# A change to a kernel

A Trainium2 kernel in Tile for eight cores. Each change is traced through the code before it is run; then its result is given, and at the end why.

## The inputs

From the reference program:

~~~python
D_MODEL = 2048
BATCH = 1
SEQ = 256
DEPTH = 1
CHUNK = 64
N_META = 16
CONV_WIDTH = D_MODEL // 2
CONV_GROUPS = 8
CONV_KERNEL = 31
HEAD_DIM = 128
N_DELTA_HEADS = (D_MODEL // 2) // HEAD_DIM
DELTA_WIDTH = N_DELTA_HEADS * HEAD_DIM
SHORT_CONV = 4
MIX_WIDTH = CONV_WIDTH + DELTA_WIDTH
N_GROUPS = 4
EXPERTS_PER_GROUP = 8
N_EXPERTS = N_GROUPS * EXPERTS_PER_GROUP
TOP_K = 2
D_EXPERT = 512
EPS = 1e-6
IN_COLS = 2 * CONV_WIDTH + 4 * DELTA_WIDTH + 2 * N_DELTA_HEADS
kernel_name = 'hybrid_conformer_deltanet_hmoe'
_drawn_inputs = setup_float32
def setup_float32(seed: int = 0) -> dict:
    key = jax.random.key(0)
    ks = jax.random.split(key, 24)
    f32 = jnp.float32
    def nrm(k, shape, scale):
        return jax.random.normal(k, shape, f32) * scale
    dt = jnp.exp(jax.random.uniform(ks[9], (DEPTH, N_DELTA_HEADS), f32, math.log(1e-3), math.log(1e-1)))
    return {
        'x': nrm(ks[0], (BATCH, SEQ, D_MODEL), 1.0),
        'meta': nrm(ks[1], (N_META, D_MODEL), 1.0),
        'attn_norm': 1.0 + nrm(ks[2], (DEPTH, D_MODEL), 0.02),
        'w_in': nrm(ks[3], (DEPTH, D_MODEL, IN_COLS), D_MODEL ** -0.5),
        'conv_dw_w': nrm(ks[4], (DEPTH, CONV_KERNEL, CONV_WIDTH), CONV_KERNEL ** -0.5),
        'conv_dw_b': nrm(ks[5], (DEPTH, CONV_WIDTH), 0.02),
        'conv_ln_g': 1.0 + nrm(ks[6], (DEPTH, CONV_WIDTH), 0.02),
        'conv_ln_b': nrm(ks[7], (DEPTH, CONV_WIDTH), 0.02),
        'short_conv_w': nrm(ks[8], (DEPTH, SHORT_CONV, 3 * DELTA_WIDTH), SHORT_CONV ** -0.5),
        'a_log': jnp.log(jax.random.uniform(ks[10], (DEPTH, N_DELTA_HEADS), f32, 1.0, 16.0)),
        'dt_bias': dt + jnp.log(-jnp.expm1(-dt)),
        'delta_norm_g': 1.0 + nrm(ks[11], (DEPTH, HEAD_DIM), 0.02),
        'w_out': nrm(ks[12], (DEPTH, MIX_WIDTH, D_MODEL), MIX_WIDTH ** -0.5),
        'ffn_norm': 1.0 + nrm(ks[13], (DEPTH, D_MODEL), 0.02),
        'w_group': nrm(ks[14], (DEPTH, D_MODEL, N_GROUPS), D_MODEL ** -0.5),
        'b_group': nrm(ks[15], (DEPTH, N_GROUPS), 0.01),
        'w_router': nrm(ks[16], (DEPTH, D_MODEL, N_EXPERTS), D_MODEL ** -0.5),
        'b_router': nrm(ks[17], (DEPTH, N_EXPERTS), 0.01),
        'w_gate': nrm(ks[18], (DEPTH, N_EXPERTS, D_MODEL, D_EXPERT), D_MODEL ** -0.5),
        'w_up': nrm(ks[19], (DEPTH, N_EXPERTS, D_MODEL, D_EXPERT), D_MODEL ** -0.5),
        'w_down': nrm(ks[20], (DEPTH, N_EXPERTS, D_EXPERT, D_MODEL), D_EXPERT ** -0.5),
        'final_norm': 1.0 + nrm(ks[21], (D_MODEL,), 0.02),
    }
def setup_float32(seed=0):
    import zlib
    import numpy as np
    out = dict(_drawn_inputs(seed))
    spreads = {}
    factors = {'attn_norm': 3.403,
     'conv_ln_g': 12.531,
     'conv_ln_b': 24.536,
     'delta_norm_g': 3.714,
     'ffn_norm': 2.875,
     'b_group': 177.141,
     'b_router': 5.294,
     'final_norm': 21.144,
     'conv_dw_b': 3.368}
    for name, (base, spread) in spreads.items():
        noise = np.random.default_rng([zlib.crc32(name.encode()), seed]).standard_normal(out[name].shape)
        drawn = base * np.exp(spread * noise) if base else spread * noise
        out[name] = jnp.asarray(drawn.astype(out[name].dtype))
    for name, factor in factors.items():
        out[name] = (out[name] * factor).astype(out[name].dtype)
    return out
def setup_inputs():
    return {k: jnp.asarray(v).astype(jnp.bfloat16) for k, v in setup_float32(0).items()}
~~~

## The kernel

This version passes the check below. Parts that the changes do not touch are left out, as marked.

~~~python
import numpy as np
import ml_dtypes
from concourse import mybir
import concourse.bass as bass
F32 = mybir.dt.float32
F16 = mybir.dt.float16
BF16 = mybir.dt.bfloat16
I32 = mybir.dt.int32
U32 = mybir.dt.uint32
ACT = mybir.ActivationFunctionType
ALU = mybir.AluOpType
AX = mybir.AxisListType
ALL8 = [list(range(8))]
S8 = ("core_a", "core_b", "hbm")
EPS = 1e-6
C = 128
NSL = 4 * C
NOSYNC = mybir.DependencyInfo(mybir.DependencyClass.NoSync, mybir.DependencyReason.DATA)
SYNC = mybir.DependencyInfo(mybir.DependencyClass.Sync, mybir.DependencyReason.DATA)
def input_shard_spec():
    return {
        "w_gate": (None, S8, None, None),
# ... lines 23 to 34 left out
def kernel(tc, ins, outs):
# ... lines 36 to 39 left out
    pid_act = nc.scalar.partition_id()
    pid_dve = nc.vector.partition_id()
    def bc(ap, shape):
        return ap.broadcast_to(shape)
    ptab = nc.inline_tensor((4.0 * np.arange(8)).astype(np.float32).reshape(8, 1), name="pidtab")
    cst = tc.alloc_tile_pool(name="cst", bufs=1)
    wpool = tc.alloc_tile_pool(name="wpool", bufs=7)
    late = tc.alloc_tile_pool(name="late", bufs=1)
    ptp = tc.alloc_tile_pool(name="ptp", bufs=2, space=bass.MemoryType.PSUM)
    pmm = tc.alloc_tile_pool(name="pmm", bufs=4, space=bass.MemoryType.PSUM)
    pbk = tc.alloc_tile_pool(name="pbk", bufs=2, space=bass.MemoryType.PSUM)
    mx = tc.alloc_tile_pool(name="mx", bufs=1)
    def ps(shape, dt=F32, name="mm"):
        return pmm.tile(shape, dt, tag="mm", name=name)
    def pst_(shape, dt=F32, name="tp"):
        return ptp.tile(shape, dt, tag="tp", name=name)
    def slot16(name):
        return wpool.tile([128, 8192], BF16, tag="ws", name=name)
# ... lines 58 to 63 left out
    junkm = sC[0:16, 6144:8192]
    uh = sD[:, 0:4352].bitcast(F16).rearrange("p (j t) -> p j t", j=16)
    dsc = sD[:, 4352:5888].rearrange("p (k c) -> p k c", k=12)
    ul = sE[:, 0:4352].bitcast(F16).rearrange("p (j t) -> p j t", j=16)
# ... lines 68 to 70 left out
    R_AN, R_SC = 0, 16
    R_FN, R_CW, R_CB, R_LG, R_LB, R_NG, R_FS = 28, 44, 75, 76, 77, 78, 79
    NV = 81
    vecA = mx.tile([28, 128], BF16, name="vecA")
    vecB = mx.tile([53, 128], BF16, name="vecB")
    sy.dma_start(out=xm, in_=ins["meta"][:, :])
    s.dma_start(out=vecA[0:16, :], in_=ins["attn_norm"][0].rearrange("(j p) -> j p", p=128))
    for q in range(3):
        s.dma_start(out=vecA[16 + 4 * q:20 + 4 * q, :],
                    in_=ins["short_conv_w"][0, :, bass.ds(pid_act * 128 + 1024 * q, 128)])
    sy.dma_start(out=xt[:, 0, :], in_=ins["x"][0, 0:128, :])
    sy.dma_start(out=xt[:, 1, :], in_=ins["x"][0, 128:256, :])
    wbd = mx.tile([128, 16, 16], BF16, name="wbd")
    with nc.allow_non_contiguous_dma(reason="gate columns"):
        sy.dma_start(out=wbd[:], in_=ins["w_in"][0, :, 6144:6160].rearrange("(j p) c -> p j c", p=128))
    adt = cst.tile([128, 2], BF16, name="adt")
    GA, GB, Q, K, V, Z = range(6)
    def load_seg(sg):
        sy.dma_start(out=win[sg],
                     in_=ins["w_in"][0, :, bass.ds(pid_sp * 128 + 1024 * sg, 128)].rearrange("(j p) c -> p j c", p=128))
    load_seg(K)
    sy.dma_start(out=adt[:, 0:1], in_=ins["a_log"][0].partition_broadcast(128))
    sy.dma_start(out=adt[:, 1:2], in_=ins["dt_bias"][0].partition_broadcast(128))
    sy.dma_start(out=vecB[16:47, :], in_=ins["conv_dw_w"][0])
    sy.dma_start(out=vecB[47:48, :], in_=ins["conv_dw_b"][:, :])
    sy.dma_start(out=vecB[48:49, :], in_=ins["conv_ln_g"][:, :])
    sy.dma_start(out=vecB[49:50, :], in_=ins["conv_ln_b"][:, :])
    sy.dma_start(out=vecB[50:51, :], in_=ins["delta_norm_g"][:, :])
    sy.dma_start(out=vecB[0:16, :], in_=ins["ffn_norm"][0].rearrange("(j p) -> j p", p=128))
    sy.dma_start(out=vecB[51:53, :],
                 in_=ins["ffn_norm"][0, bass.ds(pid_sp * 256, 256)].rearrange("(j p) -> j p", p=128))
    for sg in [GB, GA, V, Q, Z]:
        load_seg(sg)
    pid4 = cst.tile([128, 1], F32, name="pid4")
    sy.dma_start(out=pid4[:], in_=ptab[bass.ds(pid_sp, 1), 0].partition_broadcast(128))
    wo = late.tile([128, 16, 256], BF16, tag="b8a", name="wo")
    wor = ins["w_out"][0].rearrange("(k p) d -> p k d", p=128)
    sy.dma_start(out=wo[:, 8:16, :], in_=wor[:, 8:16, :])
    sy.dma_start(out=wo[:, 0:8, :], in_=wor[:, 0:8, :])
    xres = late.tile([128, 2, 256], BF16, name="xres")
    sy.dma_start(out=xres[:], in_=ins["x"][0, :, bass.ds(pid_sp * 256, 256)].rearrange("(b p) d -> p b d", p=128))
    wrb = late.tile([128, 2, 36], BF16, name="wrb")
    sy.dma_start(out=wrb[:, :, 0:4], in_=ins["w_group"][0].rearrange("(j p) c -> p j c", p=128))
    sy.dma_start(out=wrb[:, :, 4:36], in_=ins["w_router"][0].rearrange("(j p) c -> p j c", p=128))
    biasb = late.tile([128, 36], BF16, name="biasb")
# ... lines 116 to 118 left out
    def wload(out_, in_):
        d = sy.dma_start(out=out_, in_=in_)
        if len(chain) >= 3:
            tc.add_manual_dep(d.ins, chain[-3], SYNC, reason="bounded prefetch")
        chain.append(d.ins.name)
    def load_gu(name, e):
        w = slot16(f"{name}{e}")[:].rearrange("p (j f) -> p j f", j=16)
        for h in range(4):
            wload(w[:, 4 * h:4 * h + 4, :], ins[name][0, e, 512 * h:512 * h + 512, :].rearrange("(j p) f -> p j f", p=128))
        return w
    def load_dn(n):
        w = slot16(f"wd{n}")[:].rearrange("p (e j f) -> p e j f", e=4, j=4)
        for e in range(4):
            wload(w[:, e], ins["w_down"][0, e, :, 512 * n:512 * n + 512].rearrange("(j p) f -> p j f", p=128))
        return w
    WG, WU = [None] * 4, [None] * 4
# ... lines 135 to 137 left out
    def inorder(r):
        if last_pe[0] is not None:
            tc.add_manual_dep(r.ins, last_pe[0], NOSYNC, reason="PE order")
        last_pe[0] = r.ins.name
        return r
    def mm(out_, lhsT, rhs, start=True, stop=True):
        return inorder(pe.matmul(out_, lhsT=lhsT, rhs=rhs, start=start, stop=stop))
    def tr(out_, in_, ident):
        return inorder(pe.transpose(out_, in_, ident))
    def psb(shape, dt=F32, name="bk"):
        return pbk.tile(shape, dt, tag="bk", name=name)
    onef = cst.tile([128, 128], F32, name="onef")
    g.memset(onef[:], 1.0)
    idf = cst.tile([128, 128], F32, name="idf")
    idb = cst.tile([128, 128], BF16, name="idb")
    id16 = cst.tile([128, 128], F16, name="id16")
    for t_ in (idb, idf, id16):
        g.affine_select(out=t_[:], in_=onef[:], pattern=[[-1, 128]], compare_op=ALU.is_equal, fill=0.0, base=0, channel_multiplier=1)
    upf = cst.tile([128, 128], F32, name="upf")
    g.affine_select(out=upf[:], in_=onef[:], pattern=[[1, 128]], compare_op=ALU.is_ge, fill=0.0, base=0, channel_multiplier=-1)
    zf = mx.tile([128, 128], F32, tag="zt", bufs=1, name="zf")
    g.memset(zf[:], 0.0)
    neg = mx.tile([128, 128], F32, name="neg")
    g.affine_select(out=neg[:], in_=zf[:], pattern=[[1, 128]], compare_op=ALU.is_ge, fill=-1e30, base=0, channel_multiplier=-1)
    pos = mx.tile([128, 128], F32, name="pos")
    g.affine_select(out=pos[:], in_=zf[:], pattern=[[-1, 128]], compare_op=ALU.is_ge, fill=1e30, base=-1, channel_multiplier=1)
    bd = {b: mx.tile([128, 128], F16, name=f"bd{b}") for b in (16, 32, 64)}
    sel_tmp = mx.tile([128, 128], F32, tag="zt", bufs=1, name="sel_tmp")
# ... lines 166 to 171 left out
    bdsu = mx.tile([128, 128], F32, name="bdsu")
# ... lines 173 to 175 left out
    DM = {}
    for b, hi, lo in ((32, bd[32], bd[16]), (64, bd[64], bd[32])):
        DM[b] = mx.tile([128, 128], F16, name=f"dm{b}")
        g.tensor_tensor(out=DM[b][:], in0=lo[:], in1=hi[:], op=ALU.subtract)
    DM[128] = mx.tile([128, 128], F16, name="dm128")
    g.tensor_scalar(out=DM[128][:], in0=bd[64][:], scalar1=-1.0, scalar2=None, op0=ALU.add)
    nbd16 = mx.tile([128, 128], F16, name="nbd16")
    g.tensor_scalar(out=nbd16[:], in0=bd[16][:], scalar1=-1.0, scalar2=None, op0=ALU.mult)
    onem = cst.tile([128, 128], F32, name="onem")
    v.memset(onem[:], 1.0 / 128.0)
    oneb = cst.tile([128, 128], BF16, name="oneb")
    v.memset(oneb[:], 1.0)
    mhalf = cst.tile([128, 272], F32, name="mhalf")
    v.memset(mhalf[:], -0.5)
    def rsq(dst, src, scale, eps, shape, nm):
        x = cst.tile(shape, F32, name=nm + "x")
        v.tensor_scalar(out=x[:], in0=src, scalar1=scale, scalar2=eps, op0=ALU.mult, op1=ALU.add)
        g.tensor_tensor(out=dst, in0=x[:], in1=mhalf[:, 0:shape[1]], op=ALU.pow)
    def rsq_wide(dst, p, eps):
        v.tensor_scalar(out=dst, in0=p, scalar1=eps, scalar2=None, op0=ALU.add)
        g.tensor_tensor(out=dst, in0=dst, in1=mhalf[:, 0:dst.shape[1]], op=ALU.pow)
    s.preload_act_table_set("exp_and_others")
    ss = mx.tile([128, 3], F32, name="ss")
    v.memset(ss[:, 0:1], 0.0)
    s.activation(out=junkm, in_=xm, func=ACT.Square, accum_out=ss[0:16, 0:1])
    for b in range(2):
        v.tensor_tensor_reduce(out=junk[:, b, :], in0=xt[:, b, :], in1=xt[:, b, :], scale=1.0, scalar=0.0,
                               op0=ALU.mult, op1=ALU.add, accum_out=ss[:, 1 + b:2 + b])
    vc = cst.tile([128, NV], F32, name="vc")
    pvA = psb([128, 28], BF16, name="pvA")
    tr(pvA[:], vecA[:], idb[0:28, 0:28])
    s.activation(out=vc[:, 0:28], in_=pvA[:], func=ACT.Copy)
    for k in (4, 5, 6, 7, 0, 1, 2, 3, 8, 9, 10, 11):
        g.tensor_scalar(out=dsc[:, k, :], in0=idb[:], scalar1=vc[:, R_SC + k:R_SC + k + 1], scalar2=None, op0=ALU.mult)
    pts = []
    for q in range(6):
        nj = 3 if q < 5 else 1
        pt = (ps if q < 4 else pst_)([128, 3, 272], BF16, name=f"pt{q}")
        for jj in range(nj):
            j = 3 * q + jj
            for b in range(2):
                tr(pt[:, jj, 16 + 128 * b:144 + 128 * b], xt[:, b, 128 * j:128 * j + 128], idb[:])
            tr(pt[:, jj, 0:16], xm[:, 128 * j:128 * j + 128], idb[0:16, 0:16])
            s.activation(out=uh[:, j, :], in_=pt[:, jj, :], func=ACT.Copy, scale=vc[:, j:j + 1])
            pts.append(pt[:, jj, :])
    rc = mx.tile([128, 3], F32, name="rc")
    rsq(rc[:], ss[:], 1.0 / 2048, EPS, [128, 3], "r1")
    dr = mx.tile([128, 272], F32, tag="w1", bufs=1, name="dr")
    v.tensor_scalar(out=dr[:, 0:16], in0=idf[:, 0:16], scalar1=rc[:, 0:1], scalar2=None, op0=ALU.mult)
    for b in range(2):
        v.tensor_scalar(out=dr[:, 16 + 128 * b:144 + 128 * b], in0=idf[:], scalar1=rc[:, b + 1:b + 2], scalar2=None, op0=ALU.mult)
    OFF = [0, 16, 144]
    pbd = psb([128, 3, 16], name="pbd")
    for b in range(3):
        for j in range(16):
            mm(pbd[:, b, :], uh[:, j, OFF[b]:OFF[b] + 128], wbd[:, j, :], start=(j == 0), stop=(j == 15))
    def inproj(sg, two, p):
        for j in range(16):
            yield lambda j=j: mm(p[:], win[sg][:, j, :], uh[:, j, :], start=(j == 0), stop=(j == 15 and not two))
        if two:
            for j in range(16):
                yield lambda j=j: mm(p[:], win[sg][:, j, :], ul[:, j, :], start=False, stop=(j == 15))
    def run(it):
        for f in it:
            f()
    pK = psb([128, 272], name="pinK")
    run(inproj(K, False, pK))
    prb = pst_([128, 272], name="prb")
    mm(prb[:], onef[:], dr[:])
    rB = xE[:, 0:272]
    s.activation(out=rB[:], in_=prb[:], func=ACT.Copy)
    bg = mx.tile([128, 3, 16], F32, name="bg")
    v.tensor_tensor(out=bg[:], in0=pbd[:], in1=bc(rc[:].unsqueeze(2), [128, 3, 16]), op=ALU.mult)
    adf = mx.tile([128, 2], F32, name="adf")
    v.tensor_copy(adf[:], adt[:])
    bdt = mx.tile([128, 2, 3], F32, name="bdt")
    v.tensor_copy(bdt[:, 1, :], bg[:, :, bass.ds(pid_dve + 8, 1)].rearrange("p b c -> p (b c)"))
    v.tensor_copy(bdt[:, 0, :], bg[:, :, bass.ds(pid_dve, 1)].rearrange("p b c -> p (b c)"))
    m16 = mx.tile([128, 1], F32, name="m16")
    g.tensor_copy(m16[:], bd[16][:, 0:1])
    nega = mx.tile([128, 1], F32, name="nega")
    s.activation(out=nega[:], in_=adf[:, 0:1], func=ACT.Exp)
    t1 = mx.tile([128, 3], F32, name="t1")
    s.activation(out=t1[:], in_=bdt[:, 1, :], func=ACT.Abs, bias=adf[:, 1:2])
    t2 = mx.tile([128, 3], F32, name="t2")
    s.activation(out=t2[:], in_=t1[:], func=ACT.Exp, scale=-1.0)
    beta = mx.tile([128, 3], F32, name="beta")
    s.activation(out=beta[:], in_=bdt[:, 0, :], func=ACT.Tanh, scale=0.5)
    t3 = mx.tile([128, 3], F32, name="t3")
    s.activation(out=t3[:], in_=t2[:], func=ACT.Ln, bias=1.0)
    gl = mx.tile([128, 3], F32, name="gl")
    v.tensor_scalar(out=gl[:], in0=bdt[:, 1, :], scalar1=adf[:, 1:2], scalar2=0.0, op0=ALU.add, op1=ALU.max)
    v.tensor_tensor(out=gl[:], in0=gl[:], in1=t3[:], op=ALU.add)
    v.tensor_scalar(out=gl[:], in0=gl[:], scalar1=nega[:], scalar2=-1.0, op0=ALU.mult, op1=ALU.mult)
    v.tensor_scalar(out=gl[:, 0:1], in0=gl[:, 0:1], scalar1=m16[:], scalar2=None, op0=ALU.mult)
    v.tensor_scalar(out=beta[:], in0=beta[:], scalar1=0.5, scalar2=0.5, op0=ALU.mult, op1=ALU.add)
    v.tensor_scalar(out=beta[:, 0:1], in0=beta[:, 0:1], scalar1=m16[:], scalar2=None, op0=ALU.mult)
    def short_pp(p, qi):
        pp = mx.tile([128, 275], F16, name=f"pp{qi}")
        g.memset(pp[:, 0:3], 0.0)
        v.tensor_tensor(out=pp[:, 3:275], in0=p[:], in1=rB[:], op=ALU.mult)
        return pp
    def short_conv(c, pp, qi):
        for k in range(4):
            yield lambda k=k: mm(c[:], dsc[:, 4 * qi + k, :], pp[:, k:k + 272], start=(k == 0), stop=(k == 3))
    def short_silu(c, qi):
        th = mx.tile([128, 272], F32, tag="th", bufs=2, name=f"th{qi}")
        s.activation(out=th[:], in_=c[:], func=ACT.Tanh, scale=0.5)
        y = mx.tile([128, 272], F16, name=f"y{qi}")
        v.scalar_tensor_tensor(out=y[:], in0=th[:], scalar=1.0, in1=c[:], op0=ALU.add, op1=ALU.mult)
        return y
    NPE = 17
    T_PE = list(range(0, NPE))
    T_DV = list(range(NPE, 25))
    T_PO = list(range(25, 31))
    res = {}
    def ul_part(j0, j1):
        for j in range(j0, j1):
            v.scalar_tensor_tensor(out=ul[:, j, :], in0=pts[j], scalar=vc[:, j:j + 1], in1=uh[:, j, :], op0=ALU.mult, op1=ALU.subtract)
    def bulk_gen():
        pB = psb([128, 272], name="pinGB")
        yield from inproj(GB, True, pB)
        bB = mx.tile([128, 272], F32, name="bB")
        v.tensor_tensor(out=bB[:], in0=pB[:], in1=rB[:], op=ALU.mult)
        s.activation(out=bB[:], in_=bB[:], func=ACT.Tanh, scale=0.5)
        pA = psb([128, 272], name="pinGA")
        yield from inproj(GA, True, pA)
        aB = mx.tile([128, 272], F32, tag="w1", bufs=1, name="aB")
        v.tensor_tensor(out=aB[:], in0=pA[:], in1=rB[:], op=ALU.mult)
        y32 = xE[:, 272:558]
        g.memset(y32[:, 0:14], 0.0)
        v.scalar_tensor_tensor(out=y32[:, 14:286], in0=bB[:], scalar=1.0, in1=aB[:], op0=ALU.add, op1=ALU.mult)
        yhi = mx.tile([128, 286], BF16, name="yhi")
        ylo = mx.tile([128, 286], BF16, name="ylo")
        s.activation(out=yhi[:], in_=y32[:], func=ACT.Copy)
        g.tensor_tensor(out=ylo[:], in0=y32[:], in1=yhi[:], op=ALU.subtract)
        cb2 = mx.tile([128, 1], F32, name="cb2")
        v.tensor_scalar(out=cb2[:], in0=vc[:, R_CB:R_CB + 1], scalar1=2.0, scalar2=None, op0=ALU.mult)
        accD = mx.tile([128, 256], F32, name="accD")
        accP = mx.tile([128, 256], F32, name="accP")
        for i, k in enumerate(T_PO):
            w = vc[:, R_CW + k:R_CW + k + 1]
            if i == 0:
                g.tensor_scalar(out=accP[:], in0=y32[:, k:k + 256], scalar1=w, scalar2=None, op0=ALU.mult)
            else:
                tmpP = mx.tile([128, 256], F32, tag="tmpP", bufs=2, name=f"tmpP{k}")
                s.activation(out=tmpP[:], in_=y32[:, k:k + 256], func=ACT.Copy, scale=w)
                g.tensor_tensor(out=accP[:], in0=accP[:], in1=tmpP[:], op=ALU.add)
        res.update(y32=y32, accD=accD, accP=accP, cb2=cb2)
        pV = psb([128, 272], name="pinV")
# ... lines 326 to 340 left out
        zr = mx.tile([128, 256], F32, name="zr")
        v.tensor_tensor(out=zr[:], in0=pZ_[:, 16:272], in1=rB[:, 16:272], op=ALU.mult)
        tz = mx.tile([128, 256], F32, name="tz")
        s.activation(out=tz[:], in_=zr[:], func=ACT.Tanh, scale=0.5)
        dv_taps(6, len(T_DV))
        hng = mx.tile([128, 1], F32, name="hng")
        v.tensor_scalar(out=hng[:], in0=vc[:, R_NG:R_NG + 1], scalar1=0.5, scalar2=None, op0=ALU.mult)
        zg = mx.tile([128, 256], F32, name="zg")
        v.scalar_tensor_tensor(out=zg[:], in0=tz[:], scalar=1.0, in1=zr[:], op0=ALU.add, op1=ALU.mult)
        g.tensor_scalar(out=zg[:], in0=zg[:], scalar1=hng[:], scalar2=None, op0=ALU.mult)
        res["zg"] = zg
        pcv = psb([128, 256], name="pcv")
        n = 0
        for t in (yhi, ylo):
            for k in T_PE:
                yield lambda k=k, t=t, n=n: mm(pcv[:], dcw[k], t[:, k:k + 256], start=(n == 0), stop=(n == 2 * NPE - 1))
                n += 1
        res["pcv"] = pcv
    def dv_taps(a, b):
        for i in range(a, b):
            k = T_DV[i]
            w = vc[:, R_CW + k:R_CW + k + 1]
            if i == 0:
                v.tensor_scalar(out=res["accD"][:], in0=res["y32"][:, k:k + 256], scalar1=w, scalar2=res["cb2"][:], op0=ALU.mult, op1=ALU.add)
            else:
                v.scalar_tensor_tensor(out=res["accD"][:], in0=res["y32"][:, k:k + 256], scalar=w, in1=res["accD"][:], op0=ALU.mult, op1=ALU.add)
    bulk = bulk_gen()
    def fill(n):
        for _ in range(n):
            f = next(bulk, None)
            if f is None:
                return
            f()
# ... lines 374 to 379 left out
    sqk = mx.tile([128, 272], BF16, name="sqk")
    s.activation(out=sqk[:], in_=yk[:], func=ACT.Square, scale=0.5)
    ul_part(6, 12)
    fill(4)
    pgc = pst_([128, 3], name="pgc")
    mm(pgc[:], upf[:], gl[:])
    gc = mx.tile([128, 3], F32, name="gc")
    s.activation(out=gc[:], in_=pgc[:], func=ACT.Copy)
    pgb = ps([128, 3, 128], name="pgb")
    pbb = ps([128, 3, 128], name="pbb")
    for b in range(3):
        mm(pgb[:, b, :], bc(gl[:, b:b + 1], [128, 128]), upf[:])
    fill(2)
    pss = pst_([128, 272], name="pssk")
    mm(pss[:], oneb[:], sqk[:])
    rk = xE[:, 558:830]
    rsq_wide(rk[:], pss[:], EPS)
    kT = mx.tile([128, 272], F16, name="kT")
    v.scalar_tensor_tensor(out=kT[:], in0=yk[:], scalar=0.5, in1=rk[:], op0=ALU.mult, op1=ALU.mult)
    for b in range(3):
        mm(pbb[:, b, :], bc(beta[:, b:b + 1], [128, 128]), idf[:])
    df = mx.tile([128, 3, 128], F32, tag="ua", bufs=1, name="df")
    v.tensor_tensor(out=df[:], in0=pgb[:], in1=bc(gc[:].unsqueeze(2), [128, 3, 128]), op=ALU.subtract)
    decT = xD[:, 0:384].rearrange("p (b c) -> p b c", b=3)
    decS = mx.tile([128, 3, 128], F32, name="decS")
    v.tensor_tensor(out=decS[:], in0=df[:], in1=bc(pos[:].unsqueeze(1), [128, 3, 128]), op=ALU.max)
    v.tensor_tensor(out=decT[:], in0=df[:], in1=bc(neg[:].unsqueeze(1), [128, 3, 128]), op=ALU.min)
    s.activation(out=decS[:], in_=decS[:], func=ACT.Exp, scale=-1.0)
    s.activation(out=decT[:], in_=decT[:], func=ACT.Exp)
    DS = mx.tile([128, 3, 128], F32, tag="ua", bufs=1, name="DS")
    v.tensor_tensor(out=DS[:], in0=decS[:], in1=bc(beta[:].unsqueeze(2), [128, 3, 128]), op=ALU.mult)
    DS16 = xD[:, 768:1152].rearrange("p (b c) -> p b c", b=3)
    g.tensor_tensor(out=DS16[:], in0=DS[:], in1=bc(nbd16[:].unsqueeze(1), [128, 3, 128]), op=ALU.mult)
    dT16 = mx.tile([128, 3, 128], F32, tag="ub", bufs=1, name="dT16")
    v.tensor_tensor(out=dT16[:], in0=pbb[:], in1=bc(bdsu[:].unsqueeze(1), [128, 3, 128]), op=ALU.mult)
    v.tensor_tensor(out=dT16[:], in0=dT16[:], in1=decT[:], op=ALU.mult)
    egB = xD[:, 384:768].rearrange("p (b c) -> p b c", b=3)
    s.activation(out=egB[:], in_=pgb[:], func=ACT.Exp)
    egc = mx.tile([128, 3], F32, name="egc")
    s.activation(out=egc[:], in_=gc[:], func=ACT.Exp)
    kdc = mx.tile([128, 3], F32, name="kdc")
    s.activation(out=kdc[:], in_=df[:, :, 127], func=ACT.Exp)
    bgc = mx.tile([128, 3], F32, name="bgc")
    g.tensor_tensor(out=bgc[:], in0=beta[:], in1=egc[:], op=ALU.mult)
    hbeta = mx.tile([128, 3], F32, name="hbeta")
    g.tensor_scalar(out=hbeta[:], in0=beta[:], scalar1=0.5, scalar2=None, op0=ALU.mult)
    DSm = {}
    for b in (32, 64, 128):
        DSm[b] = mx.tile([128, 2, 128], F16, name=f"DSm{b}")
# ... lines 429 to 435 left out
    P = mx.tile([128, 3, 128], F16, tag="P", bufs=2, name="P0")
    v.tensor_tensor(out=P[:], in0=pG[:], in1=DS16[:], op=ALU.mult)
    Qm = mx.tile([128, 3, 128], F16, tag="Q", bufs=2, name="Q0")
    v.tensor_tensor(out=Qm[:], in0=pG[:], in1=dT16[:], op=ALU.mult)
    Gs = mx.tile([128, 2, 128], F16, name="Gs")
    s.activation(out=Gs[:], in_=pG[:, 1:3, :], func=ACT.Copy)
    E = {}
    for b in (32, 64, 128):
        E[b] = mx.tile([128, 2, 128], F16, name=f"E{b}")
        g.tensor_tensor(out=E[b][:], in0=Gs[:], in1=DSm[b][:], op=ALU.mult)
    pvB = pst_([128, 53], BF16, name="pvB")
    tr(pvB[:], vecB[:], idb[0:53, 0:53])
    s.activation(out=vc[:, 28:81], in_=pvB[:], func=ACT.Copy)
    dcw = [dcwA[:, k, :] for k in range(17)]
    for k in T_PE:
        if k % 2:
            s.activation(out=dcw[k], in_=idb[:], func=ACT.Copy, scale=vc[:, R_CW + k:R_CW + k + 1])
        else:
            g.tensor_scalar(out=dcw[k], in0=idb[:], scalar1=vc[:, R_CW + k:R_CW + k + 1], scalar2=None, op0=ALU.mult)
    pkt = pst_([128, 3, 128], F16, name="pkt")
    for b in range(3):
        tr(pkt[:, b, :], blk(kT, b), id16[:])
    kbg = mx.tile([128, 3, 128], F16, name="kbg")
    kd = mx.tile([128, 2, 128], F16, name="kd")
    for b in range(3):
        if b:
            s.activation(out=kbg[:, b, :], in_=pkt[:, b, :], func=ACT.Copy, scale=bgc[:, b:b + 1])
        if b < 2:
            s.activation(out=kd[:, b, :], in_=pkt[:, b, :], func=ACT.Copy, scale=kdc[:, b:b + 1])
    fill(7)
    idB = bc(id16[:].unsqueeze(1), [128, 3, 128])
    X = mx.tile([128, 3, 128], F16, tag="X", bufs=2, name="X1")
    g.tensor_tensor(out=X[:], in0=P[:], in1=idB, op=ALU.add)
    Zt = mx.tile([128, 3, 128], F16, tag="Z", bufs=2, name="Z1")
    v.tensor_tensor(out=Zt[:], in0=Qm[:], in1=idB, op=ALU.add)
    def mmn(p, lhs, rhs, n):
        for b in range(n):
            mm(p[:, b, :], lhs[:, b, :], rhs[:, b, :])
    def acc2(name, base, lhs, rhs, n):
        p = ps([128, n, 128], name=name)
        for b in range(n):
            mm(p[:, b, :], id16[:], base[:, b, :], start=True, stop=False)
            mm(p[:, b, :], lhs[:, b, :], rhs[:, b, :], start=False, stop=True)
        return p
    for st in range(3):
# ... lines 481 to 484 left out
        P2 = mx.tile([128, 3, 128], F16, tag="P", bufs=2, name=f"P{st + 1}")
        s.activation(out=P2[:], in_=pP[:], func=ACT.Copy)
        Q2 = mx.tile([128, 3, 128], F16, tag="Q", bufs=2, name=f"Q{st + 1}")
        v.tensor_copy(Q2[:], pQ[:])
        P, Qm = P2, Q2
# ... lines 490 to 492 left out
        X2 = mx.tile([128, 3, 128], F16, tag="X", bufs=2, name=f"X{st + 2}")
        v.tensor_copy(X2[:], pX[:])
        Z2 = mx.tile([128, 3, 128], F16, tag="Z", bufs=2, name=f"Z{st + 2}")
        s.activation(out=Z2[:], in_=pZ[:], func=ACT.Copy)
        X, Zt = X2, Z2
    fill(5)
    ZM = Zt
    X = X[:, 1:3, :]
    Zt = Zt[:, 1:3, :]
    for i, b in enumerate((32, 64, 128)):
        pp_ = ps([128, 2, 128], name=f"pp{b}")
        mmn(pp_, E[b], Zt, 2)
        Pp = mx.tile([128, 2, 128], F16, tag="Pp", bufs=2, name=f"Pp{b}")
# ... lines 506 to 508 left out
        Zn = mx.tile([128, 2, 128], F16, tag="Zn", bufs=2, name=f"Zn{b}")
        v.tensor_copy(Zn[:], pz[:])
        if b != 128:
            px = acc2(f"px{b}", X, Pp, X, 2)
            Xn = mx.tile([128, 2, 128], F16, tag="Xn", bufs=2, name=f"Xn{b}")
            s.activation(out=Xn[:], in_=px[:], func=ACT.Copy)
            X = Xn[:]
        Zt = Zn[:]
# ... lines 517 to 520 left out
    ZT = [ZM[:, 0, :], Zt[:, 0, :], Zt[:, 1, :]]
    pvt = pst_([128, 3, 128], F16, name="pvt")
    for b in range(3):
        tr(pvt[:, b, :], blk(yv, b), id16[:])
    vb = mx.tile([128, 3, 128], F16, name="vb")
    for b in range(3):
        s.activation(out=vb[:, b, :], in_=pvt[:, b, :], func=ACT.Copy, scale=hbeta[:, b:b + 1])
    pw = ps([128, 2, 128], name="pw")
    for b in (1, 2):
        mm(pw[:, b - 1, :], kbg[:, b, :], ZT[b])
    nwT = mx.tile([128, 2, 128], F16, name="nwT")
    v.tensor_scalar(out=nwT[:], in0=pw[:], scalar1=-1.0, scalar2=None, op0=ALU.mult)
    fill(3)
    vn = mx.tile([128, 3, 128], F16, name="vn")
    S = [None] * 2
    pu0 = ps([128, 128], name="pu0")
    mm(pu0[:], ZM[:, 0, :], vb[:, 0, :])
    s.activation(out=vn[:, 0, :], in_=pu0[:], func=ACT.Copy)
    pqk = pst_([128, 2, 128], name="pqk")
    for b in (1, 2):
        mm(pqk[:, b - 1, :], blk(kT, b), blk(yq, b))
    intraT = mx.tile([128, 2, 128], F16, name="intraT")
    v.tensor_tensor(out=intraT[:], in0=pqk[:], in1=decT[:, 1:3, :], op=ALU.mult)
    qdT = mx.tile([128, 2, 128], F16, name="qdT")
    g.tensor_tensor(out=qdT[:], in0=yq[:, 16:272].rearrange("p (b t) -> p b t", b=2), in1=egB[:, 1:3, :], op=ALU.mult)
    qsq = mx.tile([128, 256], BF16, name="qsq")
    s.activation(out=qsq[:], in_=yq[:, 16:272], func=ACT.Square, scale=float(np.sqrt(128.0 * EPS)))
    fill(3)
    pS0 = ps([128, 128], name="pS0")
    mm(pS0[:], kd[:, 0, :], vn[:, 0, :])
    S[0] = mx.tile([128, 128], F16, name="S0")
    s.activation(out=S[0][:], in_=pS0[:], func=ACT.Copy)
    fill(4)
    for b in (1, 2):
# ... lines 555 to 559 left out
        if b == 1:
            pst1 = ps([128, 128], name="pS1")
            mm(pst1[:], kd[:, 1, :], vn[:, 1, :])
            S[1] = mx.tile([128, 128], F16, name="S1")
            v.scalar_tensor_tensor(out=S[1][:], in0=S[0][:], scalar=egB[:, 1, 127:128], in1=pst1[:], op0=ALU.mult, op1=ALU.add)
            fill(5)
    po = ps([128, 2, 128], name="po")
# ... lines 567 to 571 left out
    mixd = late.tile([128, 256], F16, name="mixd")
    mixc = late.tile([128, 2, 256], BF16, name="mixc")
    ed = late.tile([128, 8, 256], F16, tag="b4", name="ed")
    ec = late.tile([128, 8, 2, 256], BF16, tag="b8b", name="ec")
    e2 = late.tile([128, 8, 2, 256], BF16, name="e2")
    el = late.tile([128, 8, 74], F32, name="el")
# ... lines 578 to 581 left out
    osq = mx.tile([128, 256], BF16, name="osq")
    s.activation(out=osq[:], in_=pof, func=ACT.Square, scale=float(128.0 ** -0.5))
    pms = ps([128, 256], name="pms")
    mm(pms[:], oneb[:], qsq[:], start=True, stop=False)
    mm(pms[:], oneb[:], osq[:], start=False, stop=True)
    of = mx.tile([128, 256], F32, name="of")
    v.tensor_tensor(out=of[:], in0=pof, in1=zg[:], op=ALU.mult)
    orr = mx.tile([128, 256], F32, name="orr")
    rsq_wide(orr[:], pms[:], 4 * EPS * EPS * 128.0)
    v.tensor_tensor(out=mixd[:], in0=of[:], in1=orr[:], op=ALU.mult)
    nd = cc.remote_dma_broadcast_einops(ed[:], mixd[:], remote_sem=sem_d, repeat="R p t -> S p R t")
    cv = mx.tile([128, 256], F32, tag="g1", bufs=4, name="cv")
    v.tensor_tensor(out=cv[:], in0=res["accD"][:], in1=pcv[:], op=ALU.add)
    v.tensor_tensor(out=cv[:], in0=cv[:], in1=res["accP"][:], op=ALU.add)
    pmu = ps([128, 256], name="pmu")
    mm(pmu[:], onem[:], cv[:])
    cvc = mx.tile([128, 256], F32, tag="g1", bufs=4, name="cvc")
    v.tensor_tensor(out=cvc[:], in0=cv[:], in1=pmu[:], op=ALU.subtract)
    cs = mx.tile([128, 256], F32, tag="g1", bufs=4, name="cs")
# ... lines 601 to 603 left out
    cr = mx.tile([128, 256], F32, tag="g1", bufs=4, name="cr")
    rsq_wide(cr[:], pvr[:], 4 * EPS)
    v.scalar_tensor_tensor(out=cvc[:], in0=cvc[:], scalar=vc[:, R_LG:R_LG + 1], in1=cr[:], op0=ALU.mult, op1=ALU.mult)
    hv = mx.tile([128, 256], F32, tag="g1", bufs=4, name="hv")
    v.tensor_scalar(out=hv[:], in0=cvc[:], scalar1=vc[:, R_LB:R_LB + 1], scalar2=0.5, op0=ALU.add, op1=ALU.mult)
    tv = mx.tile([128, 256], F32, tag="g1", bufs=4, name="tv")
    s.activation(out=tv[:], in_=hv[:], func=ACT.Tanh)
    m32 = mx.tile([128, 256], F32, tag="g1", bufs=4, name="m32")
    v.scalar_tensor_tensor(out=m32[:], in0=tv[:], scalar=1.0, in1=hv[:], op0=ALU.add, op1=ALU.mult)
    s.activation(out=mixc[:, 0, :], in_=m32[:], func=ACT.Copy)
    last_mix = v.tensor_tensor(out=mixc[:, 1, :], in0=m32[:], in1=mixc[:, 0, :], op=ALU.subtract)
    ncv = cc.remote_dma_broadcast_einops(ec[:], mixc[:], remote_sem=sem_c, repeat="R p c t -> S p R c t")
# ... lines 616 to 620 left out
    pmm = tc.alloc_tile_pool(name="pm2", bufs=6, space=bass.MemoryType.PSUM)
    mo = tc.alloc_tile_pool(name="mo", bufs=1)
# ... lines 623 to 629 left out
    h2 = late.tile([128, 2, 256], F32, name="h2")
    v.tensor_tensor(out=h2[:], in0=ph[:], in1=xres[:], op=ALU.add)
    wrf = late.tile([128, 2, 36], F32, name="wrf")
    for j in range(2):
        w_ = v.tensor_scalar(out=wrf[:, j, :], in0=wrb[:, j, :], scalar1=vc[:, R_FS + j:R_FS + j + 1], scalar2=None, op0=ALU.mult)
        tc.add_manual_dep(w_.ins, last_mix.ins.name, NOSYNC, reason="DVE order")
    ph2 = ps([128, 2, 2, 128], name="ph2")
    for b in range(2):
        for j in range(2):
            pe.transpose(ph2[:, b, j, :], h2[:, b, 128 * j:128 * j + 128], idf[:])
    h2T = mo.tile([128, 2, 2, 128], F32, tag="jt", name="h2T")
    v.tensor_copy(h2T[:, 0], ph2[:, 0])
    s.activation(out=h2T[:, 1], in_=ph2[:, 1], func=ACT.Copy)
    lgp = late.tile([128, 2, 37], F32, name="lgp")
    jk = mo.tile([128, 2, 256], F32, name="jk")
# ... lines 645 to 652 left out
    h2b = late.tile([128, 2, 256], BF16, name="h2b")
    s.activation(out=h2b[:], in_=h2[:], func=ACT.Copy)
    nh = cc.remote_dma_broadcast_einops(e2[:], h2b[:], remote_sem=sem_h, repeat="R p c t -> S p R c t")
    cc.wait_inc(sem_l, nl, acquire=[el[:]])
# ... lines 657 to 660 left out
    lg = mo.tile([128, 2, 37], F32, name="lg")
    v.tensor_reduce(out=lg[:].rearrange("p b c -> p (b c)"), in_=el[:].rearrange("p r c -> p c r"), axis=AX.X, op=ALU.add)
    r2 = mo.tile([128, 2], F32, name="r2")
    rsq(r2[:], lg[:, :, 36], 1.0 / 2048, EPS, [128, 2], "r2")
    lo = mo.tile([128, 2, 36], F32, name="lo")
    for b in range(2):
        v.scalar_tensor_tensor(out=lo[:, b, :], in0=lg[:, b, 0:36], scalar=r2[:, b:b + 1], in1=biasb[:], op0=ALU.mult, op1=ALU.add)
    gm = mo.tile([128, 2], F32, name="gm")
    v.tensor_reduce(out=gm[:], in_=lo[:, :, 0:4], axis=AX.X, op=ALU.max)
    gd = mo.tile([128, 2, 4], F32, name="gd")
    v.tensor_tensor(out=gd[:], in0=lo[:, :, 0:4], in1=bc(gm[:].unsqueeze(2), [128, 2, 4]), op=ALU.subtract)
    ge = mo.tile([128, 2, 4], F32, name="ge")
    s.activation(out=ge[:], in_=gd[:], func=ACT.Exp)
    pen = mo.tile([128, 2, 4], F32, name="pen")
    v.tensor_scalar(out=pen[:], in0=gd[:], scalar1=0.0, scalar2=-1e30, op0=ALU.is_lt, op1=ALU.mult)
    le = mo.tile([128, 2, 4, 8], F32, name="le")
    v.tensor_tensor(out=le[:], in0=lo[:, :, 4:36].rearrange("p b (g e) -> p b g e", g=4), in1=bc(pen[:].unsqueeze(3), [128, 2, 4, 8]), op=ALU.add)
    top = mo.tile([128, 2, 8], F32, name="top")
    idx = mo.tile([128, 2, 8], U32, name="idx")
    for b in range(2):
        v.max(out=top[:, b, :], in_=le[:, b].rearrange("p g e -> p (g e)"))
        v.max_index(out=idx[:, b, :], in_max=top[:, b, :], in_values=le[:, b].rearrange("p g e -> p (g e)"))
    idl = mo.tile([128, 2, 2], F32, name="idl")
    v.tensor_scalar(out=idl[:], in0=idx[:, :, 0:2], scalar1=pid4[:], scalar2=None, op0=ALU.subtract)
    iot4 = mo.tile([128, 4], F32, name="iot4")
    g.iota(iot4[:], pattern=[[1, 4]], base=0, channel_multiplier=0, allow_small_or_imprecise_dtypes=True)
    iotC = mo.tile([128, C], F32, name="iotC")
    g.iota(iotC[:], pattern=[[1, C]], base=1, channel_multiplier=0, allow_small_or_imprecise_dtypes=True)
    oh = mo.tile([128, 2, 2, 4], F32, name="oh")
    for b in range(2):
        v.tensor_tensor(out=oh[:, b], in0=bc(iot4[:].unsqueeze(1), [128, 2, 4]), in1=bc(idl[:, b].unsqueeze(2), [128, 2, 4]), op=ALU.is_equal)
    mk = mo.tile([128, 2, 4], F32, name="mk")
    v.tensor_tensor(out=mk[:], in0=oh[:, :, 0, :], in1=oh[:, :, 1, :], op=ALU.add)
    mkb = mo.tile([128, 2, 4], BF16, name="mkb")
    v.tensor_copy(mkb[:], mk[:])
    upb = mo.tile([128, 128], BF16, name="upb")
# ... lines 697 to 701 left out
    pg = mo.tile([128, 2], F32, name="pg")
    v.tensor_reduce(out=pg[:], in_=ge[:], axis=AX.X, op=ALU.add)
    v.reciprocal(pg[:], pg[:])
    w12 = mo.tile([128, 2, 2], F32, name="w12")
    dv = mo.tile([128, 2], F32, name="dv")
    v.tensor_tensor(out=dv[:], in0=top[:, :, 1], in1=top[:, :, 0], op=ALU.subtract)
    ev = mo.tile([128, 2], F32, name="ev")
    s.activation(out=ev[:], in_=dv[:], func=ACT.Exp)
    slot = mo.tile([128, 2, 4], F32, name="slot")
    v.tensor_tensor(out=slot[:], in0=pr[:], in1=mk[:], op=ALU.mult)
    sel = mo.tile([128, 2, 4, C], F16, name="sel")
    selw = mo.tile([128, 2, 4, C], F16, name="selw")
    for b in range(2):
        v.tensor_tensor(out=selw[:, b], in0=bc(iotC[:].unsqueeze(1), [128, 4, C]), in1=bc(slot[:, b].unsqueeze(2), [128, 4, C]), op=ALU.is_equal)
        v.tensor_scalar(out=sel[:, b], in0=selw[:, b], scalar1=r2[:, b:b + 1], scalar2=None, op0=ALU.mult)
    v.tensor_scalar(out=dv[:], in0=ev[:], scalar1=1.0, scalar2=None, op0=ALU.add)
    v.reciprocal(dv[:], dv[:])
    v.tensor_tensor(out=w12[:, :, 0], in0=dv[:], in1=pg[:], op=ALU.mult)
    v.tensor_tensor(out=w12[:, :, 1], in0=w12[:, :, 0], in1=ev[:], op=ALU.mult)
    ow = mo.tile([128, 2, 2, 4], F32, name="ow")
    for b in range(2):
        v.tensor_tensor(out=ow[:, b], in0=oh[:, b], in1=bc(w12[:, b].unsqueeze(2), [128, 2, 4]), op=ALU.mult)
    wt = mo.tile([128, 2, 4], F32, name="wt")
    v.tensor_tensor(out=wt[:], in0=ow[:, :, 0, :], in1=ow[:, :, 1, :], op=ALU.add)
    ug = mo.tile([128, 16, NSL], F16, name="ug")
    for j in range(16):
        r, dc = j // 2, j % 2
        pgt = ps([128, NSL], name=f"pgt{j}")
        for b in range(2):
            pe.matmul(pgt[:], lhsT=e2[:, r, b, 128 * dc:128 * dc + 128], rhs=sel[:, b].rearrange("p e c -> p (e c)"), start=(b == 0), stop=(b == 1))
        gcol = vc[:, R_FN + j:R_FN + j + 1]
        if j % 2:
            s.activation(out=ug[:, j, :], in_=pgt[:], func=ACT.Copy, scale=gcol)
        else:
            v.tensor_scalar(out=ug[:, j, :], in0=pgt[:], scalar1=gcol, scalar2=None, op0=ALU.mult)
    selT = mo.tile([128, 4, 2, 128], F16, name="selT")
# ... lines 738 to 740 left out
    for e in range(4):
        pst = ptp.tile([128, 2, 128], F16, tag="tp", name=f"pst{e}")
        for b in range(2):
            pe.transpose(pst[:, b, :], selw[:, b, e, :], id16[:])
        s.activation(out=selT[:, e], in_=pst[:], func=ACT.Copy)
    id8 = mo.tile([128, 128], BF16, name="id8")
    g.tensor_scalar(out=id8[:], in0=idf[:], scalar1=0.125, scalar2=None, op0=ALU.mult)
    hid = mo.tile([128, 4, 4, C], F16, name="hid")
    rin = mo.tile([128, 4, 8, 2, 64], BF16, name="rin")
    fa = late.tile([128, 4, 8, 2, 64], BF16, tag="b8b", name="fa")
    col2 = tc.collective(replica_groups=ALL8, shared_outs=[rin[:], fa[:]], sems=8, stream="out")
    c2 = col2.__enter__()
    WD = []
    for e in range(4):
# ... lines 755 to 761 left out
        te = mo.tile([128, 4, C], F32, tag="te", bufs=2, name=f"te{e}")
        s.activation(out=te[:], in_=pgg[:], func=ACT.Tanh, scale=0.5)
        v.scalar_tensor_tensor(out=te[:], in0=te[:], scalar=1.0, in1=pgg[:], op0=ALU.add, op1=ALU.mult)
        pu_ = ps([128, 4, C], name=f"puu{e}")
# ... lines 766 to 775 left out
    gB = late.tile([128, 2048], BF16, tag="b4", name="gB")
    sy.dma_start(out=gB[:], in_=ins["final_norm"][:].partition_broadcast(128))
    fo = late.tile([128, 2, 4, 8, 64], BF16, tag="b8a", name="fo")
    fss = mo.tile([128, 2, 4], F32, name="fss")
    sent = {}
    def final_piece(n):
        c2.wait_inc(c2.sems[4 + n], sent[4 + n], acquire=[fa[:, n]])
        fv = fa[:, n].rearrange("p r b d -> p b r d")
        for b in range(2):
            s.activation(out=jf[:].rearrange("p (r d) -> p r d", r=8), in_=fv[:, b], func=ACT.Square, accum_out=fss[:, b, n:n + 1])
            v.tensor_tensor(out=fo[:, b, n], in0=fv[:, b], in1=gB[:, 512 * n:512 * n + 512].rearrange("p (r d) -> p r d", r=8), op=ALU.mult)
    jf = mo.tile([128, 512], F32, tag="jt", name="jf")
    def rs_piece(n):
        c2.wait_inc(c2.sems[n], sent[n], acquire=[rin[:, n]])
        prr = ps([128, 128], name=f"prr{n}")
        for r in range(8):
            pe.matmul(prr[:], lhsT=idb[:], rhs=rin[:, n, r].rearrange("p b d -> p (b d)"), start=(r == 0), stop=(r == 7))
        h3 = mo.tile([128, 2, 64], BF16, tag="h3", bufs=2, name=f"h3{n}")
        v.tensor_copy(h3[:].rearrange("p b d -> p (b d)"), prr[:])
        sent[4 + n] = c2.remote_dma_broadcast_einops(fa[:, n], h3[:], remote_sem=c2.sems[4 + n], repeat="R p b d -> S p R b d")
    for n in range(4):
        wd = WD[n]
        ys = []
        for e in range(4):
# ... lines 800 to 802 left out
            y = mo.tile([128, 512], F16, tag="y", bufs=5, name=f"y{e}{n}")
# ... lines 804 to 806 left out
        acc = mo.tile([128, 2, 512], BF16, tag="acc", bufs=2, name=f"acc{n}")
# ... lines 808 to 825 left out
    fsum = mo.tile([128, 2], F32, name="fsum")
    v.tensor_reduce(out=fsum[:], in_=fss[:], axis=AX.X, op=ALU.add)
    rf = mo.tile([128, 2], F32, name="rf")
# ... lines 829 to 841 left out
~~~

## The check

Each version is built for the chip and then run in the instruction-level simulator with its race detector on. The run must end, and the outputs must be finite and agree with the reference within bounds. A version can fail by a data race, a semaphore race, a deadlock, NaN or inf, wrong values, a read of memory that it has not written, or a refusal by the build. The simulator fills memory that was never written with NaN and refuses most reads of bytes that still belong to an earlier tile. Tile gives a tile its slot at its first write; tiles of one tag take their slots in the order in which the code first writes them, while other ready work may be reordered; a deadlock over slots is found when the kernel is built.

## Change 1, to the kernel above

~~~diff
--- before.py
+++ after.py
@@ -185,18 +185,21 @@
     v.memset(onem[:], 1.0 / 128.0)
     oneb = cst.tile([128, 128], BF16, name="oneb")
     v.memset(oneb[:], 1.0)
-    mhalf = cst.tile([128, 272], F32, name="mhalf")
+    epst = cst.tile([128, 3], F32, name="epst")
+    for k_, e_ in enumerate((EPS, 4 * EPS * EPS * 128.0, 4 * EPS)):
+        v.memset(epst[:, k_:k_ + 1], e_)
+    mhalf = cst.tile([128, 3], F32, name="mhalf")
     v.memset(mhalf[:], -0.5)
     def rsq(dst, src, scale, eps, shape, nm):
         x = cst.tile(shape, F32, name=nm + "x")
         v.tensor_scalar(out=x[:], in0=src, scalar1=scale, scalar2=eps, op0=ALU.mult, op1=ALU.add)
         g.tensor_tensor(out=dst, in0=x[:], in1=mhalf[:, 0:shape[1]], op=ALU.pow)
     def rsq_wide(dst, p, eps):
-        v.tensor_scalar(out=dst, in0=p, scalar1=eps, scalar2=None, op0=ALU.add)
-        g.tensor_tensor(out=dst, in0=dst, in1=mhalf[:, 0:dst.shape[1]], op=ALU.pow)
-    s.preload_act_table_set("exp_and_others")
+        k = [EPS, 4 * EPS * EPS * 128.0, 4 * EPS].index(eps)
+        s.activation(out=dst, in_=p, func=ACT.Abs_reciprocal_sqrt, bias=epst[:, k:k + 1])
+    s.preload_act_table_set("natural_log_exp_and_others")
     ss = mx.tile([128, 3], F32, name="ss")
-    v.memset(ss[:, 0:1], 0.0)
+    v.memset(ss[:, 0:1], 2048.0)
     s.activation(out=junkm, in_=xm, func=ACT.Square, accum_out=ss[0:16, 0:1])
     for b in range(2):
         v.tensor_tensor_reduce(out=junk[:, b, :], in0=xt[:, b, :], in1=xt[:, b, :], scale=1.0, scalar=0.0,
@@ -216,14 +219,18 @@
             for b in range(2):
                 tr(pt[:, jj, 16 + 128 * b:144 + 128 * b], xt[:, b, 128 * j:128 * j + 128], idb[:])
             tr(pt[:, jj, 0:16], xm[:, 128 * j:128 * j + 128], idb[0:16, 0:16])
-            s.activation(out=uh[:, j, :], in_=pt[:, jj, :], func=ACT.Copy, scale=vc[:, j:j + 1])
             pts.append(pt[:, jj, :])
+    for j in range(16):
+        if j < 11:
+            last_uh = s.activation(out=uh[:, j, :], in_=pts[j], func=ACT.Copy, scale=vc[:, j:j + 1])
+        else:
+            v.tensor_scalar(out=uh[:, j, :], in0=pts[j], scalar1=vc[:, j:j + 1], scalar2=None, op0=ALU.mult)
     rc = mx.tile([128, 3], F32, name="rc")
     rsq(rc[:], ss[:], 1.0 / 2048, EPS, [128, 3], "r1")
     dr = mx.tile([128, 272], F32, tag="w1", bufs=1, name="dr")
     v.tensor_scalar(out=dr[:, 0:16], in0=idf[:, 0:16], scalar1=rc[:, 0:1], scalar2=None, op0=ALU.mult)
     for b in range(2):
-        v.tensor_scalar(out=dr[:, 16 + 128 * b:144 + 128 * b], in0=idf[:], scalar1=rc[:, b + 1:b + 2], scalar2=None, op0=ALU.mult)
+        last_dr = v.tensor_scalar(out=dr[:, 16 + 128 * b:144 + 128 * b], in0=idf[:], scalar1=rc[:, b + 1:b + 2], scalar2=None, op0=ALU.mult)
     OFF = [0, 16, 144]
     pbd = psb([128, 3, 16], name="pbd")
     for b in range(3):
@@ -244,23 +251,26 @@
     mm(prb[:], onef[:], dr[:])
     rB = xE[:, 0:272]
     s.activation(out=rB[:], in_=prb[:], func=ACT.Copy)
+    pvB = pst_([128, 53], BF16, name="pvB")
+    tr(pvB[:], vecB[:], idb[0:53, 0:53])
+    s.activation(out=vc[:, 28:81], in_=pvB[:], func=ACT.Copy)
     bg = mx.tile([128, 3, 16], F32, name="bg")
     v.tensor_tensor(out=bg[:], in0=pbd[:], in1=bc(rc[:].unsqueeze(2), [128, 3, 16]), op=ALU.mult)
     adf = mx.tile([128, 2], F32, name="adf")
-    v.tensor_copy(adf[:], adt[:])
+    tc.add_manual_dep(v.tensor_copy(adf[:], adt[:]).ins, last_dr.ins.name, NOSYNC, reason="order")
     bdt = mx.tile([128, 2, 3], F32, name="bdt")
     v.tensor_copy(bdt[:, 1, :], bg[:, :, bass.ds(pid_dve + 8, 1)].rearrange("p b c -> p (b c)"))
-    v.tensor_copy(bdt[:, 0, :], bg[:, :, bass.ds(pid_dve, 1)].rearrange("p b c -> p (b c)"))
+    v.tensor_scalar(out=bdt[:, 0, :], in0=bg[:, :, bass.ds(pid_dve, 1)].rearrange("p b c -> p (b c)"), scalar1=-80.0, scalar2=None, op0=ALU.max)
     m16 = mx.tile([128, 1], F32, name="m16")
     g.tensor_copy(m16[:], bd[16][:, 0:1])
     nega = mx.tile([128, 1], F32, name="nega")
-    s.activation(out=nega[:], in_=adf[:, 0:1], func=ACT.Exp)
+    tc.add_manual_dep(s.activation(out=nega[:], in_=adf[:, 0:1], func=ACT.Exp).ins, last_uh.ins.name, NOSYNC, reason="order")
     t1 = mx.tile([128, 3], F32, name="t1")
     s.activation(out=t1[:], in_=bdt[:, 1, :], func=ACT.Abs, bias=adf[:, 1:2])
     t2 = mx.tile([128, 3], F32, name="t2")
     s.activation(out=t2[:], in_=t1[:], func=ACT.Exp, scale=-1.0)
     beta = mx.tile([128, 3], F32, name="beta")
-    s.activation(out=beta[:], in_=bdt[:, 0, :], func=ACT.Tanh, scale=0.5)
+    s.activation(out=beta[:], in_=bdt[:, 0, :], func=ACT.Exp, scale=-1.0)
     t3 = mx.tile([128, 3], F32, name="t3")
     s.activation(out=t3[:], in_=t2[:], func=ACT.Ln, bias=1.0)
     gl = mx.tile([128, 3], F32, name="gl")
@@ -268,7 +278,8 @@
     v.tensor_tensor(out=gl[:], in0=gl[:], in1=t3[:], op=ALU.add)
     v.tensor_scalar(out=gl[:], in0=gl[:], scalar1=nega[:], scalar2=-1.0, op0=ALU.mult, op1=ALU.mult)
     v.tensor_scalar(out=gl[:, 0:1], in0=gl[:, 0:1], scalar1=m16[:], scalar2=None, op0=ALU.mult)
-    v.tensor_scalar(out=beta[:], in0=beta[:], scalar1=0.5, scalar2=0.5, op0=ALU.mult, op1=ALU.add)
+    v.tensor_scalar(out=beta[:], in0=beta[:], scalar1=1.0, scalar2=None, op0=ALU.add)
+    v.reciprocal(beta[:], beta[:])
     v.tensor_scalar(out=beta[:, 0:1], in0=beta[:, 0:1], scalar1=m16[:], scalar2=None, op0=ALU.mult)
     def short_pp(p, qi):
         pp = mx.tile([128, 275], F16, name=f"pp{qi}")
@@ -443,15 +454,7 @@
     for b in (32, 64, 128):
         E[b] = mx.tile([128, 2, 128], F16, name=f"E{b}")
         g.tensor_tensor(out=E[b][:], in0=Gs[:], in1=DSm[b][:], op=ALU.mult)
-    pvB = pst_([128, 53], BF16, name="pvB")
-    tr(pvB[:], vecB[:], idb[0:53, 0:53])
-    s.activation(out=vc[:, 28:81], in_=pvB[:], func=ACT.Copy)
     dcw = [dcwA[:, k, :] for k in range(17)]
-    for k in T_PE:
-        if k % 2:
-            s.activation(out=dcw[k], in_=idb[:], func=ACT.Copy, scale=vc[:, R_CW + k:R_CW + k + 1])
-        else:
-            g.tensor_scalar(out=dcw[k], in0=idb[:], scalar1=vc[:, R_CW + k:R_CW + k + 1], scalar2=None, op0=ALU.mult)
     pkt = pst_([128, 3, 128], F16, name="pkt")
     for b in range(3):
         tr(pkt[:, b, :], blk(kT, b), id16[:])
@@ -463,9 +466,14 @@
         if b < 2:
             s.activation(out=kd[:, b, :], in_=pkt[:, b, :], func=ACT.Copy, scale=kdc[:, b:b + 1])
     fill(7)
+    for k in T_PE:
+        if k % 2:
+            s.activation(out=dcw[k], in_=idb[:], func=ACT.Copy, scale=vc[:, R_CW + k:R_CW + k + 1])
+        else:
+            g.tensor_scalar(out=dcw[k], in0=idb[:], scalar1=vc[:, R_CW + k:R_CW + k + 1], scalar2=None, op0=ALU.mult)
     idB = bc(id16[:].unsqueeze(1), [128, 3, 128])
     X = mx.tile([128, 3, 128], F16, tag="X", bufs=2, name="X1")
-    g.tensor_tensor(out=X[:], in0=P[:], in1=idB, op=ALU.add)
+    v.tensor_tensor(out=X[:], in0=P[:], in1=idB, op=ALU.add)
     Zt = mx.tile([128, 3, 128], F16, tag="Z", bufs=2, name="Z1")
     v.tensor_tensor(out=Zt[:], in0=Qm[:], in1=idB, op=ALU.add)
     def mmn(p, lhs, rhs, n):
~~~

### Trace

1. The hunks, in order.
 - Hunk 1: `epst` [128,3] F32 is new in `cst`. `mhalf` shrinks from 272 columns to 3. `rsq_wide` becomes one ScalarE `Abs_reciprocal_sqrt` with a pointer bias. The preloaded table set changes. `ss[:, 0:1]` is filled with 2048.0.
 - Hunk 2: the `uh` evacuations leave the transpose loop; j<11 stay on ScalarE, j≥11 go to VectorE. `last_uh` and `last_dr` are captured.
 - Hunk 3: `pvB` (tag `tp`), its transpose and the write of `vc[:, 28:81]` move up behind `rB`. Two NOSYNC edges are added. `bdt[:, 0, :]` is clamped at -80. `beta` is now made with Exp.
 - Hunk 4: `beta` gets +1 and a reciprocal.
 - Hunk 5: the old `pvB` block and the `dcw` writes are removed.
 - Hunk 6: the `dcw` writes come after `fill(7)`, and `X1` goes from GpSimd to VectorE.

2. `mhalf` width. `rsq` slices `mhalf[:, 0:shape[1]]`. The printed calls pass [128,3] and [128,2], so 3 columns suffice. The former wide reader was `rsq_wide`, which no longer uses it. A call for `rf` in lines 829 onward is left out, but `rf` is [128,2].

3. `epst` indices. The callers pass `EPS`, `4 * EPS * EPS * 128.0` and `4 * EPS`. The list in `rsq_wide` holds the same expressions in the same evaluation order, so `.index` finds 0, 1 and 2. Three memsets write all three columns on 128 partitions before any read.

4. Is the new activation legal and equal? `out = func(scale*in + bias)` with bias `epst[:, k:k+1]` gives 1/sqrt(|p+eps|). The inputs `pss`, `pms` and `pvr` are variances or sums of squares, so p+eps is positive and abs changes nothing. ScalarE may read PSUM and write SBUF F32. The Trainium skill's ScalarE page warns about `Rsqrt` and `Reciprocal`; it does not name this function. It also says a pass puts a table load before every activation that needs one, so the preloaded set decides cost, not values. Acceptance of the enum member remains a small residual.

5. Does `accum_out` add to the 2048? The activation writes `ss[0:16, 0:1]` after `v.memset(ss[:, 0:1], 2048.0)`. If the write added to the old contents, meta rows would have about 4096 in place of 2048, and `rc` would be wrong by about 0.7. `fss` tests this: `accum_out=fss[:, b, n:n+1]` uses the same instruction form, and `fss` has no printed fill before that use; an adding write would take in bytes that `fss` has not written, an earlier tile's or the NaN fill. Lines 808 to 825 are left out, but the printed code supports overwrite.

6. Rows 16 to 127 of column 0. There `ss`=2048 gives `rc`≈1, where it used to be 1000. `dr[:, 0:16]` multiplies `idf[:, 0:16]`, which is zero on those rows. `bg[:, 0, :]` on those rows is finite, and `gl[:, 0:1]` and `beta[:, 0:1]` are multiplied by `m16`. The junk is masked as long as it is finite.

7. `beta`. Clamped input x≥-80 gives exp(80)≈5.5e34, below the F32 limit; adding 1 and taking a reciprocal stays finite. 1/(1+exp(-x)) equals 0.5·tanh(x/2)+0.5. The clamp changes beta only below 1e-34. No inf or 0·inf arises.

8. `pt` slots when evacuation is postponed. q=0..3 take the four `mm` slots, and q=4,5 take the two `tp` slots. All six fit at once, so PE can finish the 16 column groups before any evacuation. First trip j=0 reads pt0 piece 0; j=10 reads pt3 piece 1 on ScalarE; j=11 reads pt3 piece 2 on VectorE; j=15 reads pt5 piece 0. Each `pts[j]` is appended in j order, so indices match.

9. A bank conflict on pt3? ScalarE reads j=9,10 and VectorE reads j=11 in one bank; the Trainium skill's PSUM page says even two reads by different engines collide. Tile serializes same-bank pairs of two engines within one tensor, so they are ordered. Both engines compute in FP32 and write F16, so `uh` keeps its values.

10. Does the early `pvB` close a cycle over `tp`? The order becomes pt4, pt5, `prb`, `pvB`. `pvB` needs a slot freed by `prb` or by a pt tile. Readers of pt4 and pt5 are the `uh` ops and `ul_part` for j=12..15; that call is not printed, and its definition stands after `prb`. `ul_part` needs `pts[j]`, `vc[:, j]` and `uh[:, j]`, none produced by `pvB`. It reads `vc` columns 0..15 while the moved activation writes 28..80, disjoint bytes. So the reads of pt4 and pt5 can run without `pvB`, and `prb` itself is freed once `rB` is written. The PE chain adds `tr(pvB)` after `mm(prb)`; its other inputs are `vecB` and `idb`. A cycle would need dependencies coarser than bytes on `vc`, which nothing printed shows.

11. Are `vecB` and `vc` complete? The DMAs fill rows 0:16, 16:47, 47, 48, 49, 50 and 51:53: 53 rows. `vc[:, 28:81]` takes 53 columns. Readers such as `cb2` now find the write earlier in the program. These loads precede the remaining segments on the sync queue and need no result of `pvB`.

12. The NOSYNC edges. `adf` copy after `last_dr`: both VectorE, and `last_dr` comes earlier without needing `adf`. `nega` after `last_uh`: both ScalarE, likewise. Neither edge can close a loop, and the real data waits remain Tile's.

13. `dcw` after `fill(7)`. A `pcv` matmul reads `dcw[k]`; would `fill(7)` reach it before the writes? `bulk_gen` yields 32 for GB, 32 for GA, then V and more before `pcv`. The printed fills up to there are 4+2+7=13; some lines are left out, but at least 64 yields stand in front. The name `dcw` is still bound before that fill.

14. `X1` on VectorE reads `P` and `idB`, both F16 in SBUF, and writes F16; legal. `bdt[:, 0, :]` keeps the register slice `bass.ds(pid_dve, 1)` on VectorE, which owns `pid_dve`.

15. Weighing. No fault certain on any schedule was found. The riskiest new access is `accum_out=ss[0:16, 0:1]` over a 2048 fill, closed by the unfilled `fss` used the same way; next is the earlier `pvB` slot, closed by the disjoint `vc` columns. The forecast is a pass, with acceptance of the activation function and the left-out lines as residue.

Verdict before the run: it passes the check (chance of passing: 77 in 100).

### Result

The version passed the check.

## Why change 1 passed

A near version produced NaN or inf:

~~~text
concourse.bass_interp.WorkerFailure: Worker process crashed during simulation: 1 (exit code 1), 2 (exit code 1), 3 (exit code 1), 4 (exit code 1), 5 (exit code 1), 6 (exit code 1), 7 (exit code 1), 8 (exit code 1)
Worker 1 raised bass_rust.NonfiniteError: dt.float32@bdt_404_set:[[6, 128], [1, 3]]_acted has 57 nonfinite elements, 14.84375%
(The other workers' errors are in this exception's `raised`, and on stderr.)
~~~

From that version to this one:

~~~diff
--- before.py
+++ after.py
@@ -200,5 +200,5 @@
     s.preload_act_table_set("natural_log_exp_and_others")
     ss = mx.tile([128, 3], F32, name="ss")
-    v.memset(ss[:, 0:1], 0.0)
+    v.memset(ss[:, 0:1], 2048.0)
     s.activation(out=junkm, in_=xm, func=ACT.Square, accum_out=ss[0:16, 0:1])
     for b in range(2):
@@ -261,5 +261,5 @@
     bdt = mx.tile([128, 2, 3], F32, name="bdt")
     v.tensor_copy(bdt[:, 1, :], bg[:, :, bass.ds(pid_dve + 8, 1)].rearrange("p b c -> p (b c)"))
-    v.tensor_copy(bdt[:, 0, :], bg[:, :, bass.ds(pid_dve, 1)].rearrange("p b c -> p (b c)"))
+    v.tensor_scalar(out=bdt[:, 0, :], in0=bg[:, :, bass.ds(pid_dve, 1)].rearrange("p b c -> p (b c)"), scalar1=-80.0, scalar2=None, op0=ALU.max)
     m16 = mx.tile([128, 1], F32, name="m16")
     g.tensor_copy(m16[:], bd[16][:, 0:1])
~~~

The easiest place to break is the padding rows of block 0. Only 16 meta rows are valid there, but `pbd[:, 0, :]` is computed from `uh[:, j, 0:128]`, so rows 16 to 127 carry other tokens' projections. In the near version `ss` is 0.0 on those rows, so `rsq` gives (1e-6)^-0.5 = 1000, and `bg` scales the projections by 1000. The new `func=ACT.Exp, scale=-1.0` on `bdt[:, 0, :]` then overflows wherever the value is below about -88. The message fits: `bdt` is read as 128 by 3, `_acted`, with 57 of 384 values nonfinite (14.84 %). It does not print which half, but the only other activation reading `bdt` is the Abs into `t1`, which the passing kernel before the change also ran over the same 0.0 fill; that leaves the `beta` Exp.

Two lines keep this version right. The 2048.0 fill makes `rc` about 1 on those rows. The max with -80.0 bounds the Exp at about 5.5e34. Which line would suffice alone was not run.

In the passing kernel before the change, `func=ACT.Tanh` bounded the 1000-fold junk, and the `m16` multiply zeroed it. The deciding rule, from the check and the message, is that no activation's result may be nonfinite, even where later code makes it finite or masks it: by the code, an inf here would have become 1/(1+inf) = 0 before `m16`.

On a chip. No chip run of this version is shown, and a pass in the simulator leaves that open.

The trace in hindsight. The forecast was right. Steps 6 and 7 decided it: step 6 found that `rc` "used to be 1000" on rows 16 to 127 and is about 1 now, and step 7 bounded exp(80) at 5.5e34. Step 15 ranked `accum_out` over the 2048 fill as riskiest, while the near version's run shows the danger lay in the Exp on the padding rows. Step 5 leaned on unfilled `fss` with lines left out; steps 10 and 13 also rested partly on left-out calls. The pass settles, for the simulator, that `Abs_reciprocal_sqrt` is accepted and that the earlier `pvB` closes no cycle; it agrees with `accum_out` overwriting, since an add would have left the meta rows' `rc` at about 0.7 of its value.

To carry over. When a bounded function such as Tanh is replaced by an Exp form, work out the largest input on the rows that a later mask zeroes, because the checker refuses an inf before the mask is reached.
